# A change to a kernel

A Trainium2 kernel in raw Bass. Each change is traced through the code before it is run; then its result is given, and at the end why.

## The inputs

From the reference program:

~~~python
D_MODEL = 1024
BATCH = 1
SEQ = 256
DEPTH = 1
GDN_HEADS = 8
GDN_HEAD_DIM = 128
GDN_WIDTH = GDN_HEADS * GDN_HEAD_DIM
SSD_HEADS = 16
SSD_HEAD_DIM = 64
SSD_WIDTH = SSD_HEADS * SSD_HEAD_DIM
SSD_GROUPS = 2
SSD_STATE = 128
BC_WIDTH = SSD_GROUPS * SSD_STATE
MIX_WIDTH = GDN_WIDTH + SSD_WIDTH
CONV_K = 7
CHUNK = 64
N_EXPERTS = 16
EXPERT_FF = 512
EC_FACTOR = 2
EPS = 1e-6
DT_MIN = 1e-3
DT_MAX = 0.1
CONV_CH = 3 * GDN_WIDTH + SSD_WIDTH + 2 * BC_WIDTH
GATE_CH = GDN_WIDTH + SSD_WIDTH
SCALAR_CH = 4 * GDN_HEADS + 2 * SSD_HEADS
PROJ_OUT = CONV_CH + GATE_CH + SCALAR_CH
F32 = jnp.float32
DEPTH_2 = 2
BLOCK = 128
NEG = -1e30
MLA_HEADS = 8
MLA_Q_RANK = 256
MLA_KV_RANK = 128
MLA_NOPE = 64
MLA_ROPE = 32
MLA_V = 64
MLA_WIDTH = MLA_HEADS * MLA_V
ROPE_THETA = 10000.0
SWA_HEADS = 8
SWA_KV_HEADS = 2
SWA_GROUP = SWA_HEADS // SWA_KV_HEADS
SWA_HEAD_DIM = 64
SWA_WINDOW = 128
SWA_WIDTH = SWA_HEADS * SWA_HEAD_DIM
SWA_KV_WIDTH = SWA_KV_HEADS * SWA_HEAD_DIM
N_BRANCH = 3
def setup_inputs(seed=0):
    out = dict(first_inputs(seed))
    for name, value in second_inputs(seed + 1).items():
        if name != "x":
            out[name + "_2"] = value
    return out
def setup_inputs(seed=0):
    import zlib
    import numpy as np
    out = dict(_drawn_inputs(seed))
    spreads = {}
    factors = {'conv_b': 3.408,
     'gdn_norm_w': 4.728,
     'ssd_D': 5.606,
     'ssd_norm_w': 3.967,
     'norm2_w': 3.921,
     'b_ada_2': 2.773,
     'g_q_2': 8.0,
     'g_kv_2': 3.103,
     'sink_2': 28.578,
     'lam_k1_2': 8.0,
     'lam_k2_2': 19.842,
     'lam_q2_2': 2.817,
     'g_sub_2': 3.165}
    for name, (base, spread) in spreads.items():
        noise = np.random.default_rng([zlib.crc32(name.encode()), seed]).standard_normal(out[name].shape)
        drawn = base * np.exp(spread * noise) if base else spread * noise
        out[name] = __import__('jax').numpy.asarray(drawn.astype(out[name].dtype))
    for name, factor in factors.items():
        out[name] = (out[name] * factor).astype(out[name].dtype)
    return out
~~~

## The kernel

This version passes the check below. Parts that the changes do not touch are left out, as marked.

~~~python
import math
from contextlib import ExitStack
import concourse.bass as bass
from concourse import mybir
import numpy as np
P = 128
F32 = mybir.dt.float32
F32R = mybir.dt.float32r
ALU = mybir.AluOpType
ACT = mybir.ActivationFunctionType
AX_X = mybir.AxisListType.X
EPS = 1e-6
T = 256
# ... lines 14 to 16 left out
GH, GD = 8, 128
# ... lines 18 to 20 left out
CONV_CH = 3 * GH * GD + SH * SP_ + 2 * SG * P
CT = CONV_CH // P
GATE_CH = GH * GD + SH * SP_
# ... lines 24 to 46 left out
BLK = 4096
RING = 5
COLW = 512
# ... lines 50 to 53 left out
V_GPRE = 3 * P + CT
V_GQ = V_GPRE + L2 * DK
V_GKV = V_GQ + L2 * 2
V_BADA = V_CB + CT
MODS = 3 * DK
V_GSUB = V_BADA + L2 * MODS
V_C = V_GSUB + L2
class Steps:
    def __init__(self, sem, names):
        self.sem, self.names, self.n = sem, names.split(), 0
    def at(self, name, r=0):
        return r * len(self.names) + self.names.index(name) + 1
    def one(self, name):
        due = self.names[self.n % len(self.names)]
        assert due == name, (due, name)
        self.n += 1
        return 1
def t5_bucket(rel):
    nb = BUCKETS // 2
    exact = nb // 2
    n = np.abs(rel)
    nf = np.maximum(n, 1).astype(np.float32)
    large = exact + (np.log(nf / np.float32(exact)) / np.float32(math.log(MAX_DIST / exact))
                     * np.float32(nb - exact)).astype(np.int32)
    return np.where(rel > 0, nb, 0) + np.where(n < exact, n, np.minimum(large, nb - 1))
LEVELS = (5, 6)
def constants_mixer():
    i = np.arange(P)
    row, col = i[:, None], i[None, :]
    eye = np.eye(P)
    parts = [eye, np.ones((P, P)), col >= row, col <= row,
             np.where(col >= row, 0.0, NEG), np.where(col <= row, 0.0, NEG)]
    for b in LEVELS:
        m = np.where((row // (2 << b) == col // (2 << b)) & (row // (1 << b) % 2 == 1)
                     & (col // (1 << b) % 2 == 0), -1.0, eye)
        parts += [m, m.T]
    parts += [row // SQ == col // SQ]
    return np.stack(parts, 1).astype(np.float32)
def constants_experts():
    return np.broadcast_to(np.arange(1, CAP + 1, dtype=np.float32), (P, CAP)).copy()
def constants_attention():
    pos = np.arange(T, dtype=np.float32)
    inv = np.float32(10000.0) ** (-np.arange(0, ROPE, 2, dtype=np.float32) / np.float32(ROPE))
    ang = (pos[:, None] * inv[None, :]).astype(np.float32)
    cs = np.concatenate([np.cos(ang), np.sin(ang)], 1).astype(np.float32)
    cs = cs.reshape(TT, P, ROPE).transpose(1, 0, 2).reshape(P, TT * ROPE)
    ex = np.eye(P, dtype=np.float32)[::-1]
    rel = np.arange(RELS) - (T - 1)
    hot = np.zeros((P, 2 * T), np.float32)
    hot[t5_bucket(rel), np.arange(RELS)] = 1
    far = np.zeros((P, 2 * T), np.float32)
    far[:HS, :RELS] = np.where(np.abs(rel) <= WINDOW, 0, NEG)
    return np.concatenate([cs, ex, hot, far], 1).astype(np.float32)
LAM_INIT = [0.8 - 0.6 * math.exp(-0.3 * l) for l in range(L2)]
SCALE_M = float(QK_M) ** -0.5
def stream_plan():
    plan = [("w_in", 0, 0, DK, n * COLW, COLW) for n in range((CONV_CH + GATE_CH) // COLW)]
    for l in range(L2):
        plan += [("w_ada_2", l, 0, DK, n * COLW, COLW) for n in range(3 * D // COLW)]
    for k in range(0, MT, DK):
        plan += [("w_out", 0, k, DK, half * COLW, COLW) for half in range(2)]
    for g in range(NE // EG):
        for e in range(g * EG, (g + 1) * EG, 2):
            plan += [(w, (e, e + 1), k, DK // 2, 0, FF) for w in ("w_gate", "w_up") for k in (0, DK // 2)]
        for e in range(g * EG, (g + 1) * EG, 2):
            plan += [("w_down", (e, e + 1), k, FF // P // 2, 0, D) for k in (0, FF // P // 2)]
    for l in range(L2):
        for b in range(3):
            section = [("w_in_2", l, 0, DK, c0, n) for c0, n in SECTIONS[b]]
            plan += section if b == 0 else section[1:]
            gate = [("w_in_2", l, 0, DK, GATES0 + b * D + c * COLW, COLW) for c in range(2)]
            latent = [("w_uq_2", l, 0, RQ // P, 0, HM * QK_M), ("w_ukv_2", l, 0, RKV // P, 0, HM * (NOPE + VM))]
            plan += gate[0:1] + latent + gate[1:] if b == 0 else gate
            if b < 2:
                plan.append(("w_in_2", l, 0, DK, *SECTIONS[b + 1][0]))
            plan.append((("w_o_mla_2", "w_o_swa_2", "w_o_diff_2")[b], l, 0, BRANCH // P, 0, D))
        plan += [("w_out_2", l, 0, DK, half * COLW, COLW) for half in range(2)]
    return plan
SPLIT = ("w_in_2", "w_o_mla_2", "w_o_swa_2", "w_o_diff_2", "w_out_2")
SECTIONS = [[(0, 512), (512, 416)], [(928, 512), (1440, 256), (1696, 512)],
            [(2208, 512), (2720, 512), (3232, 512), (3744, 512)]]
GATES0 = 4256
def hybrid_kernel(nc, A, out, scratch):
    plan = stream_plan()
# ... lines 138 to 144 stand in the diff
            return ctx.enter_context(nc.semaphore(name))
        def sb(name, *dims, where=None):
            return (where or ctx).enter_context(nc.sbuf_tensor(name, [P, *dims], F32))
        def twin(name, *dims, where=None):
            with ExitStack() as first:
                a = sb(name, *dims, where=first)
            return a, (where or ctx).enter_context(nc.sbuf_tensor(name + "_r", [P, *dims], F32R))
        bank = [ctx.enter_context(nc.psum_tensor(f"bank{i}", [P, 512], F32)) for i in range(8)]
        ring, ring_r = zip(*[twin(f"ring{i}", BLK) for i in range(RING - 1)])
        with ExitStack() as first:
            ring += (sb(f"ring{RING - 1}", BLK, where=first),)
        with ExitStack() as first:
            hq_r = first.enter_context(nc.sbuf_tensor("hq_r", [P, 2, HI], F32R))
        qkT = sb("qkT", 2 * HM, T)
        w_hi, w_hi_r = zip(*[twin(f"w_hi{i}", HI) for i in range(2)])
        xres = sb("xres", TT, D)
        xT, xT_r = twin("xT", DK, T)
        cols = sb("cols", 4 * P)
        eye = sb("eye", P)
        small = sb("small", 64)
        ccol = sb("ccol", DK)
        modc = sb("modc", L2 * MODS)
        g_sub = sb("g_sub", L2)
        one32 = sb("one32", 1)
        w_r = sb("w_r", DK, NE)
        slots = sb("slots", CAP)
        n2_rows = sb("n2_rows", DK)
        with ExitStack() as st:
            tri = sb("tri", 6 + 2 * len(LEVELS) + 1, P, where=st)
            nmask_r, eye_r = (st.enter_context(nc.sbuf_tensor(n, [P, k, P], F32R)) for n, k in (("nmask_r", 4), ("eye_r", 1)))
# ... lines 175 to 181 stand in the diff
            sa = sb("sa", TT, NSB, where=st)
            sl = sb("sl", TT, NSB, where=st)
            dt = sb("dt", TT, NSB, where=st)
            g = sb("g", TT, NSC, where=st)
            gc = sb("gc", TT, NSC, where=st)
            neg_eg = sb("neg_eg", TT, NSC, where=st)
            eg = sb("eg", TT, NSC, where=st)
            ed = sb("ed", TT, NSC, where=st)
            beta = sb("beta", TT, 2 * GH, where=st)
            nbias = sb("nbias", TT, 2 * GH, where=st)
            bed = sb("bed", TT, 2 * GH, where=st)
# ... lines 193 to 198 stand in the diff
                wscal = sb("wscal", DK, SCAL, where=s2)
                acc = sb("acc", 4, T, where=s2)
                raw = sb("raw", 4, T + CONV_K - 1, where=s2)
            with ExitStack() as s2:
                gates = sb("gates", TT, GATE_CH, where=s2)
            xn = w_hi[0][:].rearrange("p (t d) -> p t d", t=TT)
            knat = w_hi[0][:].rearrange("p (t d) -> p t d", t=TT)
            vnat = w_hi[1][:].rearrange("p (t d) -> p t d", t=TT)
            free = cT[:, VT0:BT0, :].rearrange("p a n -> p (a n)")
            def tiles(lo, n):
                return free[:, lo * P:(lo + n) * P].rearrange("p (i n) -> p i n", i=n)
            def four(v, lo):
                return v[:, lo:lo + 4 * P].rearrange("p (i n) -> p i n", i=4)
            LT = ring[2][:].rearrange("p (h i n) -> p h i n", h=GH, i=4)
            qkd = ring[3][:].rearrange("p (h i n) -> p h i n", h=GH, i=4)
            nsq = [ring[3][:, i * 512:(i + 1) * 512] for i in range(8)]
            work4 = ring[RING - 1][:]
            E = [four(work4, 512 * i) for i in range(2)]
            prod, Uin, Uraw = work4[:, 0:2048], work4[:, 2048:3072], work4[:, 3072:4096]
            V, T1 = late_all[:].rearrange("p a n -> p (a n)")[:, 512:1536], late_all[:].rearrange("p a n -> p (a n)")[:, 1536:1792]
            G, U, Xf, Yf = ([four(work4, 1024 * i + 512 * s) for s in range(2)] for i in range(4))
            Yc, Xc = [free[:, i * 1024:(i + 1) * 1024].rearrange("p (h c d n) -> p h c d n", h=GH, c=TT, d=2) for i in range(2)]
            X, Y = ([four(free, 2048 + 1024 * i + 512 * s) for s in range(2)] for i in range(2))
            QS, R = [G[s][:, 0:2] for s in range(2)], [G[s][:, 2:4] for s in range(2)]
            cbm = tiles(0, 8).rearrange("p (g c d) n -> p g c d n", g=SG, c=TT)
            df = [t.rearrange("p (d j) n -> p d j n", d=2) for t in (tiles(8, 8), ring[2][:, 0:1024].rearrange("p (i n) -> p i n", i=8))]
            tm = [t.rearrange("p (d j) n -> p d j n", d=2) for t in (tiles(16, 8), ring[2][:, 1024:2048].rearrange("p (i n) -> p i n", i=8))]
            xw = [cT[:, KT0 + 2 * i:KT0 + 2 * i + 2, :].rearrange("p a n -> p (a n)") for i in range(4)]
            hst = [free[:, (24 + 4 * i) * P:(28 + 4 * i) * P] for i in range(2)]
            yint = late
            onat = knat
            ynat = vnat
            mixT = cT[:, 0:MT, :]
        post = ctx.enter_context(ExitStack())
# ... lines 233 to 238 stand in the diff
        with ExitStack() as st:
            xn2, xn2_r = twin("xn2", TT, D, where=st)
            with ExitStack() as s2:
                xn2_hi = s2.enter_context(nc.sbuf_tensor("xn2_hi", [P, TT, D], F32R))
            hid = sb("hid", 2, FF, where=st)
            hidT = sb("hidT", 2, FF, where=st)
            f_norm = sb("f_norm", D, where=st)
            aff = sb("aff", TT, NE, where=st)
            affT = sb("affT", T, where=st)
            work = sb("work", T, where=st)
            best = sb("best", 8, where=st)
            seqs = sb("seqs", T, where=st)
            ones_t = sb("ones_t", T, where=st)
            posn = sb("posn", TT, NE, where=st)
            sel = w_hi_r[0][:, 0:TT * NE * CAP].rearrange("p (t n) -> p t n", t=TT)
            selw = w_hi[0][:, TT * NE * CAP:2 * TT * NE * CAP].rearrange("p (t n) -> p t n", t=TT)
            rel_c = w_hi[1][:, 0:P + 4 * T]
            table = w_hi[1][:, P + 4 * T:P + 6 * T]
            xsT = sb("xsT", DK, NE * CAP, where=st)
            selwT = sb("selwT", NE // EG, T, where=st)
            strips = sb("strips", HS + HD, BIAS_W, where=st)
            ysb = strips[:].rearrange("p h n -> p (h n)")[:, 0:NE // EG * D].rearrange("p (g n) -> p g n", g=NE // EG)
            relb = sb("relb", HS + HD, where=st)
            lam = sb("lam", 4, L2, DD, where=st)
            lsum = sb("lsum", 2, L2, where=st)
            stat = sb("stat", 16, where=st)
            assert nc.sbuf_bytes_remaining > 0
        with ExitStack() as st:
            y = sb("y", TT, D, where=st)
            xn3 = y
            z = [sb(f"z{i}", TT, BRANCH, where=st) for i in range(2)]
            with ExitStack() as first:
                hp_r = first.enter_context(nc.sbuf_tensor("hp_r", [P, HI], F32R))
            prob = sb("prob", 2, 2, T, where=st)
            probT = sb("probT", 2, 512, where=st)
            oa = sb("oa", TT, BRANCH, where=st)
            oT, oT_r = twin("oT", BRANCH // P, T, where=st)
            oT_hi, xT_hi = (st.enter_context(nc.sbuf_tensor(n, [P, k, T], F32R)) for n, k in (("oT_hi", BRANCH // P), ("xT_hi", DK)))
            tmp = sb("tmp", 2, 512, where=st)
            nmx = sb("nmx", 2, 2, where=st)
            smx = sb("smx", TT, HS, where=st)
            ssum = sb("ssum", TT, HS, where=st)
            rr = sb("rr", TT, HS, where=st)
            krt = sb("krt", TT, ROPE, where=st)
            stat3 = sb("stat3", 16, where=st)
            with ExitStack() as first:
                hg_r = first.enter_context(nc.sbuf_tensor("hg_r", [P, HI], F32R))
            gs = sb("gs", TT, D, where=st)
            qm, kf = [v[:].rearrange("p t d -> p (t d)")[:, 0:TT * HM * QK_M].rearrange("p (t n) -> p t n", t=TT) for v in (y, gs)]
            with ExitStack() as s2:
                cqkv = oa[:].rearrange("p t d -> p (t d)")[:, 0:TT * (RQ + RKV + ROPE)].rearrange("p (t n) -> p t n", t=TT)
                cqT = oT[:, 0:3, :]
                kvm = sb("kvm", TT, HM * (NOPE + VM), where=s2)
                qmT, kmT = qkT[:, 0:HM], qkT[:, HM:2 * HM]
            with ExitStack() as s2:
                qbT = sb("qbT", 4, T, where=s2)
                kbT = sb("kbT", 2, T, where=s2)
                vb = sb("vb", TT, KVS * DS, where=s2)
                qcT, kcT = qkT[:, 0:HD], qkT[:, HD:2 * HD]
                vc = qkT[:, 2 * HD:3 * HD].rearrange("p a n -> p (a n)").rearrange("p (t n) -> p t n", t=TT)
            assert nc.sbuf_bytes_remaining > 0
        TRI = dict(ones=tri[:, 1, :], fw=tri[:, 2, :], bw=tri[:, 3, :])
        gmask = {b: tri[:, 6 + 2 * i:8 + 2 * i, :] for i, b in enumerate(LEVELS)}
        own = tri[:, 6 + 2 * len(LEVELS), :]
        blocks, inverses = (nc.dram_tensor(n, (P, SQ * SQ), F32, kind="Internal").ap() for n in ("blocks", "inverses"))
# ... lines 304 to 310 stand in the diff
            + [("conv_w", V_CW + i * P, i * V_CW_TILE * CT, min(V_CW_TILE, CONV_K - i * V_CW_TILE) * CT) for i in range(3)] \
            + [("b_ada_2", V_BADA, 0, L2 * MODS), ("g_sub_2", V_GSUB, 0, L2), ("c_2", V_C, 0, DK)] \
            + [("g_pre_2", V_GPRE, 0, L2 * DK), ("g_q_2", V_GQ, 0, L2 * 2), ("g_kv_2", V_GKV, 0, L2)]
        N_ROWS = len(ROW_LOADS)
        ROWS_IN = [V_C + DK, V_CW_TILE * CT, V_CW_TILE * CT, V_GKV + L2 - 3 * P]
        N_SMALL = 1 + 2 * 2 + 1
        def parts(block):
            name, i, k0, nk, c0, n = block
            if isinstance(i, tuple):
                return [A[name][0, e].rearrange("(p k) n -> p (k n)", p=P)[:, k0 * n:(k0 + nk) * n] for e in i]
            return [A[name][i].rearrange("(k p) n -> p k n", p=P)[:, k0:k0 + nk, c0:c0 + n]]
        def arrived(n):
            return 16 * sum(len(parts(plan[m])) for m in range(n + 1) if slot[m] == slot[n])
        def block_free(n):
            if plan[n][0] in SPLIT:
                return hi_read, max(h for h, part in enumerate(parts_of) if part[0] == n) + 1
            return used, sum(block[0] not in SPLIT for block in plan[:n + 1])
        hi_done, lo_done = Steps(sem("hi_done"), "piece"), Steps(sem("lo_done"), "piece")
        hi_read = sem("hi_read")
        hi_home, home_of = [], {}
        for h, (n, i, m) in enumerate(parts_of):
            name, l, _, _, c0, w = plan[n]
            if name == "w_in_2" and l and (c0, w) == SECTIONS[0][0]:
                home = ("g", "p")[i]
            elif name == "w_in_2" and (c0, w) == SECTIONS[0][1] or name == "w_out_2" and c0 == 0:
                home = ("q0", "q1")[i]
            else:
                home = ("w0", "w1")[sum(v[0] in ("w0", "w1") for v in hi_home) % 2]
            hi_home.append((home, home_of.get(home)))
            home_of[home] = h
        homes = dict(w0=w_hi_r[0][:], w1=w_hi_r[1][:], q0=hq_r[:, 0, :], q1=hq_r[:, 1, :], g=hg_r[:], p=hp_r[:])
        def part_views(h):
            n, i, m = parts_of[h]
            nk, w = plan[n][3], plan[n][5]
            return [v[slot[n]][:, 0:nk * w].rearrange("p (k n) -> p k n", k=nk)[:, :, i * w // m:(i + 1) * w // m]
                    for v in (ring, ring_r)] + [homes[hi_home[h][0]][:, 0:nk * w // m].rearrange("p (k n) -> p k n", k=nk)]
        def piece(q):
            return [v[:, q % 2 * v.shape[1] // 2:(q % 2 + 1) * v.shape[1] // 2] for v in part_views(q // 2)]
        act_chain, dve_chain, pool_chain = sem("act_chain"), sem("dve_chain"), sem("pool_chain")
        front_pe = Steps(sem("front_pe"), "cols x0 x1 x2 x3 scal cs")
        front_act = Steps(sem("front_act"), "rms n0 n1 n2 n3 n4 n5 n6 n7 beta eg ed")
        front_dve = Steps(sem("front_dve"), "cols xn0 xn1 g gc done")
        masks_in = sem("masks_in")
        margins, front_sz, front_sl = sem("margins"), sem("front_sz"), sem("front_sl")
        conv_pe = Steps(sem("conv_pe"), "pair")
        conv_in = Steps(sem("conv_in"), "copy")
        conv_tap0 = Steps(sem("conv_tap0"), "tap0")
        conv_dve = Steps(sem("conv_dve"), "tile")
        conv_pool = Steps(sem("conv_pool"), "tile")
        conv_out = Steps(sem("conv_out"), "tile")
        gate_pe = Steps(sem("gate_pe"), "block")
        gate_act = Steps(sem("gate_act"), "block")
        norm_sq = Steps(sem("norm_sq"), "pair")
        norm_pe = Steps(sem("norm_pe"), "pair")
        norm_act = Steps(sem("norm_act"), "pair")
        norm_dve = Steps(sem("norm_dve"), "pair")
        nat_pe = Steps(sem("nat_pe"), "bank")
        nat_out = Steps(sem("nat_out"), "bank")
        NAT = [(vnat, VT0, t, q) for t in range(TT) for q in range(2)] \
            + [(xnat, XT0, t, q) for t in range(TT) for q in range(2)] \
            + [(bnat, BT0, 0, 0)] \
            + [(knat, KT0, t, q) for t in range(TT) for q in range(2)]
        kq_pe, e_act, lt_dve = Steps(sem("kq_pe"), "kq decay"), Steps(sem("e_act"), "E"), Steps(sem("lt_dve"), "LT qkd")
        blocks_out, blocks_in, inv_out, inv_in = map(sem, ("blocks_out", "blocks_in", "inv_out", "inv_in"))
        lt_pool = Steps(sem("lt_pool"), "diagonal")
        inv_dve = Steps(sem("inv_dve"), "V XY")
        gdn_pool = [Steps(sem(f"gdn_pool{s}"), "X Y") for s in range(2)]
        gdn_pe = [Steps(sem(f"gdn_pe{s}"), "P5 X5 Y5 P6 Y6 u S K2 Q2 u2 o") for s in range(2)]
        gdn_dve = [Steps(sem(f"gdn_dve{s}"), "G5 Y5 G6 us r u2 o") for s in range(2)]
        gdn_act = [Steps(sem(f"gdn_act{s}"), "X5 Y6 u S Q2") for s in range(2)]
        ssd_decay_pe = Steps(sem("ssd_decay_pe"), "decay")
        ssd_y_pe = Steps(sem("ssd_y_pe"), "y")
        ssd_dif_dve = Steps(sem("ssd_dif_dve"), "dif")
        ssd_min_pool = Steps(sem("ssd_min_pool"), "unit")
        ssd_dx_pool = Steps(sem("ssd_dx_pool"), "chunk")
        ssd_tm_dve = Steps(sem("ssd_tm_dve"), "tm")
        ssdo_dve, ssdy_dve = Steps(sem("ssdo_dve"), "unit"), Steps(sem("ssdy_dve"), "state")
        ssd_act = Steps(sem("ssd_act"), "exp")
        ssdh_pe = Steps(sem("ssdh_pe"), "cb")
        ssdh_dve = Steps(sem("ssdh_dve"), "cbm")
# ... lines 391 to 400 left out
        mixT_pe = Steps(sem("mixT_pe"), "bank")
# ... lines 402 to 410 left out
        rt_act = Steps(sem("rt_act"), "rms n0 n1 n2 n3 exp affT")
# ... lines 412 to 423 left out
        ln_act = Steps(sem("ln_act"), "n0 n1 n2 n3")
# ... lines 425 to 477 left out
        def conv_mine(pool):
            return [n for n in range(CT) if (n % 4 == 3 and n < CT - 1) == pool]
        def tap(n, j):
            c = V_CW + j // V_CW_TILE * P + j % V_CW_TILE * CT + n
# ... lines 482 to 484 left out
        def _(sp):
# ... lines 486 to 497 left out
            for n, (name, _, _, nk, _, w) in enumerate(plan):
                if slot[n] in slot[:n]:
                    sp.wait_ge(*block_free(max(m for m in range(n) if slot[m] == slot[n])))
                if n == n1:
                    sp.wait_ge(mix_ssd.sem, 1)
                for i, src in enumerate(parts(plan[n])):
                    dst = ring[slot[n]][:, i * nk * w:(i + 1) * nk * w]
                    if not isinstance(plan[n][1], tuple):
                        dst = dst.rearrange("p (k n) -> p k n", k=nk)
                    sp.dma_start(dst, src).then_inc(landed[slot[n]], 16)
# ... lines 508 to 521 left out
        def _(pe):
            taken = [0]
            def take(name):
                n = taken[0]
                taken[0] += 1
                got, _, _, nk, _, w = plan[n]
                assert got == name, (got, name)
                nk *= len(parts(plan[n]))
                pe.wait_ge(landed[slot[n]], arrived(n))
                return ring[slot[n]][:, 0:nk * w].rearrange("p (k n) -> p k n", k=nk)
# ... lines 532 to 537 left out
            def take_split(name):
                n = taken[0]
                taken[0] += 1
                assert plan[n][0] == name and parts_of[part[0]][:2] == (n, 0), (plan[n], name)
# ... lines 542 to 623 left out
            def kq_decay(h):
                if h == 0:
                    pe.wait_ge(conv_in.sem, CT)
# ... lines 627 to 630 left out
                for c in range(TT):
                    kc = cT[:, KT0 + h, c * P:(c + 1) * P]
                    mm(bank[h % 2][:, c * P:(c + 1) * P], kc, kc)
                    last = mm(bank[h % 2][:, (2 + c) * P:(3 + c) * P], kc, cT[:, QT0 + h, c * P:(c + 1) * P])
# ... lines 635 to 644 left out
            def nat_bank(i):
                dst, t0, t, q = NAT[i]
                b = i % 4
                if i == 0:
                    pe.wait_ge(conv_out.sem, CT)
# ... lines 650 to 653 left out
                for j in range(4):
                    k, tt = (t0 + 4 * q + j, t) if t0 != BT0 else (t0 + j % 2, j // 2)
                    last = tr(bank[b][:, j * P:(j + 1) * P], cT[:, k, tt * P:(tt + 1) * P])
# ... lines 657 to 696 left out
            for r in range(GH // 2):
# ... lines 698 to 750 left out
                    last.then_inc(p_.sem, p_.one("S"))
                for s in range(2):
                    h = 2 * r + s
                    p_, d_, a_ = gdn_pe[s], gdn_dve[s], gdn_act[s]
                    pe.wait_ge(a_.sem, a_.at("S", r))
                    for i, (c, d) in enumerate(SECOND):
                        last = mm(q4(B_[s], i), cT[:, KT0 + h, c * P:(c + 1) * P], LT[:, h, 2 + i, :])
                    last.then_inc(p_.sem, p_.one("K2"))
                    for i, (c, d) in enumerate(SECOND):
                        last = mm(q4(D_[s], i), cT[:, QT0 + h, c * P:(c + 1) * P], LT[:, h, 2 + i, :])
# ... lines 761 to 779 left out
            for gi in range(SG):
                for c in range(TT):
                    last = mm(q4(bank[0], 2 * gi + c), cT[:, BT0 + gi, c * P:(c + 1) * P], cT[:, CT0 + gi, c * P:(c + 1) * P])
# ... lines 783 to 806 left out
            for u in range(8):
# ... lines 808 to 815 left out
                else:
                    pe.wait_ge(ssds_act.sem, v + 1)
                    mm(bank[7][:], cT[:, CT0 + v // 2, (1 - sd) * P:(2 - sd) * P], hst[v % 2]
# ... lines 819 to 1226 left out
        def _(act):
# ... lines 1228 to 1232 left out
            def f(o, i, fn, scale=1.0, bias=0.0, **kw):
                return nc.scalar.activation(o, i, fn, scale=scale, bias=bias, **kw)
            def split_hi(h, most=99):
                for q in range(hi_done.n, min(2 * h + 2, 2 * len(parts_of), hi_done.n + most)):
                    n = parts_of[q // 2][0]
                    raw_, _, hi = piece(q)
                    if q % 2 == 0:
                        act.wait_ge(landed[slot[n]], arrived(n))
# ... lines 1241 to 1243 left out
                        elif home == "q0":
                            act.wait_ge(*block_free(max(m for m in range(n2) if slot[m] == RING - 1)))
                        if plan[n][0] == "w_out_2" and home == "q0":
                            act.wait_ge(un_V.sem, 8 * (3 * plan[n][1] + 3))
                        if home == "g":
                            act.wait_ge(bo_dve.sem, 12 * plan[n][1])
                    f(hi, raw_, ACT.Copy).then_inc(hi_done.sem, hi_done.one("piece"))
            def rms(ssq, r, n):
                return f(r, ssq, ACT.Sqrt, scale=1.0 / n, bias=EPS)
# ... lines 1253 to 1271 left out
            f(sl[:], sa[:], ACT.Ln, bias=1.0).then_inc(front_sl, 1)
            def conv_silu(n):
# ... lines 1274 to 1277 left out
                f(cT[:, n, :], acc[:, n % 4, :], ACT.Silu).then_inc(conv_out.sem, 1)
            def squares(i):
                act.wait_ge(conv_out.sem, 2 * i + 2)
                f(nsq[i], cT[:, 2 * i:2 * i + 2, :].rearrange("p a n -> p (a n)"), ACT.Square).then_inc(norm_sq.sem, 1)
            def inverse_norms(i0):
                for i in range(i0, i0 + 4):
                    act.wait_ge(norm_pe.sem, i + 1)
                    n = GD if i < 4 else 1
                    last = f(nsq[i], bank[4 + i % 4][:], ACT.Ln, scale=float(n), bias=EPS * n)
# ... lines 1287 to 1290 left out
            for n in range(CT):
# ... lines 1292 to 1299 left out
                f(acc[:, i, :], raw[:, i, 0:T], ACT.Identity, scale=cols[:, V_CW + n:V_CW + n + 1],
                  bias=cols[:, V_CB + n:V_CB + n + 1]).then_inc(conv_tap0.sem, 1)
# ... lines 1302 to 1311 left out
            for n in range(CT - 3, CT):
# ... lines 1313 to 1326 left out
            for h in range(GH):
# ... lines 1328 to 1330 left out
                for c in range(TT):
                    for d in range(2):
                        i = 2 * c + d
                        last = f(E[h % 2][:, i, :], bank[2 + h % 2][:, i * P:(i + 1) * P], ACT.Exp,
                                 bias=nbias[:, c, d * GH + h:d * GH + h + 1])
# ... lines 1336 to 1365 left out
                    act.wait_ge(p_.sem, p_.at("S", r))
                    f(LT[:, h, 2:4, :], bank[3 * s][:, 0:2 * P].rearrange("p (i n) -> p i n", i=2), ACT.Copy
                      ).then_inc(a_.sem, a_.one("S"))
# ... lines 1369 to 1376 left out
            for t in range(TT):
                for h in range(GH):
                    last = f(cT[:, h, t * P:(t + 1) * P], onat[:, t, h * GD:(h + 1) * GD], ACT.Square,
# ... lines 1380 to 1382 left out
            link(f(r_, r_, ACT.Ln, scale=1.0 / GD, bias=EPS))
# ... lines 1384 to 1428 left out
            def bias_out(h):
                act.wait_ge(pre_pe.sem, pre_pe.at(f"b{h}"))
                f(bias[:, h, :], bank[3 + 3 * (h % 2)][:, 0:BIAS_W], ACT.Copy).then_inc(pre_act.sem, pre_act.one(f"b{h}"))
# ... lines 1432 to 1464 left out
            def ln_copies(l, t):
                for i in range(2):
                    act.wait_ge(ln_pe.sem, ln_pe.at(f"x{2 * t + i}", l))
                    for j in range(4):
                        k = 4 * i + j
                        last = f(xT[:, k, t * P:(t + 1) * P], bank[2 * t + i][:, j * P:(j + 1) * P], ACT.Identity,
                                 scale=s_col[:, l, k:k + 1], bias=modc[:, l * MODS + k:l * MODS + k + 1])
# ... lines 1472 to 1482 left out
            for l in range(L2):
                for b in range(3):
# ... lines 1485 to 1549 left out
                    for it in range(UNITS + 1):
                        if it < UNITS:
# ... lines 1552 to 1557 left out
                            for m in range(2):
                                src = bank[u % 2][:, m * T:(m + 1) * T] if b == 0 else prob[:, u % 2, m, :]
                                last = f(prob[:, u % 2, m, :], src, ACT.Exp, scale=SCALE_M if b == 0 else 1.0,
                                         bias=nmx[:, u % 2, m:m + 1], accum_out=ssum[:, t, 2 * i + m:2 * i + m + 1])
# ... lines 1562 to 1602 left out
                for t in range(TT):
                    for half in range(2):
# ... lines 1605 to 1607 left out
                        if half == 0:
                            link(f(stat3[:, c:c + 1], stat3[:, c:c + 1], ACT.Identity, scale=1.0 / D, bias=EPS))
                    f(stat3[:, 12 + t:13 + t], stat3[:, c + 1:c + 2], ACT.Sqrt, scale=1.0 / D, bias=stat3[:, c:c + 1]
# ... lines 1611 to 1621 left out
        def _(dve):
# ... lines 1623 to 1676 left out
            def normed(i):
                dve.wait_ge(norm_act.sem, i + 1)
                v = cT[:, 2 * i:2 * i + 2, :]
# ... lines 1680 to 1854 left out
            sq = cT[:, KT0:KT0 + DK, :].rearrange("p (c a) n -> p c (a n)", c=TT)
# ... lines 1856 to 1992 left out
            for l in range(L2):
                for b in range(3):
# ... lines 1995 to 2020 left out
                    def maxima(u):
# ... lines 2022 to 2027 left out
                        if b:
# ... lines 2029 to 2031 left out
                            bv = bias[:, 2 * i:2 * i + 2, w0:w0 + T] if b == 1 else \
                                bias[:, HS + i:HS + i + 1, w0:w0 + T].to_broadcast([P, 2, T])
# ... lines 2034 to 2268 left out
~~~

## The check

Each version is built for the chip and then run in the instruction-level simulator with its race detector on. The run must end, and the outputs must be finite and agree with the reference within bounds. A version can fail by a data race, a semaphore race, a deadlock, NaN or inf, wrong values, a read of memory that it has not written, or a refusal by the build. The simulator fills memory that was never written with NaN and refuses most reads of bytes that still belong to an earlier tile.

## Change 1, to the kernel above

~~~diff
--- before.py
+++ after.py
@@ -138,7 +138,7 @@
     parts_of = [(n, i, -(-k * w // HI)) for n, (name, _, _, k, _, w) in enumerate(plan) if name in SPLIT
                 for i in range(-(-k * w // HI))]
     n1, n2 = (next(n for n, block in enumerate(plan) if block[0] == name) for name in ("w_gate", "w_in_2"))
-    slot = [n % 2 if n < n1 else (n - n1 + 2) % RING if n < n2 else (n - n2) % (RING - 1) for n in range(len(plan))]
+    slot = [n % 2 if n < n1 else RING if n == n1 else (n - n1 + 1) % RING if n < n2 else (n - n2) % (RING - 1) for n in range(len(plan))]
     ctx = ExitStack()
     with ctx:
         def sem(name):
@@ -175,7 +175,6 @@
             brow = sb("brow", NSC, where=st)
             arow = sb("arow", NSC, where=st)
             drow = sb("drow", SH, where=st)
-            cT = sb("cT", CT, T, where=st)
             xnat = sb("xnat", TT, SH * SP_, where=st)
             bnat = sb("bnat", TT, SG * P, where=st)
             sz = sb("sz", TT, NSB, where=st)
@@ -193,6 +192,7 @@
             dted = sb("dted", TT, NSC, where=st)
             ntmp = sb("ntmp", 2, 512, where=st)
             late_all = sb("late", 4, 512, where=st)
+            cT = sb("cT", CT, T, where=st)
             late = [late_all[:, i, :] for i in range(4)]
             with ExitStack() as s2:
                 rows = sb("rows", 4, P, where=s2)
@@ -233,6 +233,7 @@
         rot = sb("rot", TT, ROPE, where=post)
         g_post = sb("g_post", L2, D, where=post)
         bias = sb("bias", HS + HD, BIAS_W, where=post)
+        ring += (bias[:].rearrange("p h n -> p (h n)"),)
         s_col = sb("s_col", L2, DK, where=post)
         sink = sb("sink", L2, HS, where=post)
         nlam = sb("nlam", L2, where=post)
@@ -304,7 +305,7 @@
         def block_rows(v, d, q):
             return bass.AP(tensor=v.tensor, offset=(d * 64 + q * 16) * SQ * SQ, ap=[[SQ, SQ], [SQ * SQ, GH * TT], [1, SQ]])
         load_x, load_eye, load_tri, load_rows, load_small = map(sem, ("load_x", "load_eye", "load_tri", "load_rows", "load_small"))
-        landed = [sem(f"landed{i}") for i in range(RING)]
+        landed = [sem(f"landed{i}") for i in range(RING + 1)]
         used = sem("used")
         ROW_LOADS = [("norm1_w", V_N1, 0, DK), ("norm2_w", V_N2, 0, DK), ("ssd_norm_w", V_SSD, 0, DK),
                      ("gdn_norm_w", V_GDN, 0, 1), ("conv_b", V_CB, 0, CT)] \
~~~

### Trace

1. The hunks in order:
   - `slot` sends block n1 (first `w_gate`) to index 5 and later expert blocks to `(n - n1 + 1) % RING`.
   - `cT` leaves its place before `xnat`.
   - `cT` now stands after `late_all`.
   - `ring` gains element 5, a flat view of `bias`.
   - `landed` gets six semaphores.

2. Shape. An expert block is two parts of 4*512 = 2048 floats, 4096 in all. `bias` has HS+HD heads of BIAS_W. `constants_attention` and the slices `w0:w0 + T` suggest 12*384 = 4608, although those constants are left out. The block fits, stays on 128 partitions and is fp32. `dst` slices an access pattern instead of a tensor, which is legal. `ring_r[5]` would not exist, but `part_views` indexes only SPLIT blocks, whose slots are 0..3.

3. Slots by hand. The expert blocks number 4*(8+4) = 48.
   - Old i=0,1,2,3,4: slots 2,3,4,0,1. New: 5,2,3,4,0.
   - New i=24: slot 0. New i=47: slot 3.
   - Does any reused slot lack a wait? `if slot[n] in slot[:n]` computes the predecessor from the new list, and slot 5 is never reused.
   - `arrived` for n1 gives 32, matching two DMAs of 16 on `landed[5]`. No other in-flight stream shares that semaphore, so a full count means landed data, as the Trainium skill's DMA page requires.

4. First use of slots 2, 3 and 4. They hold `LT`, `qkd` and `work4` in the mixer. `sp.wait_ge(mix_ssd.sem, 1)` still stands at n1, ahead of n1+1..n1+3 on the same SP sequencer, so their issue remains behind it.

5. What does slot 5 overwrite? Post and mixer stacks start at one address. `rot` is 64 floats and `g_post` 2048, so `bias` starts at 2112 and block n1 covers 2112..6208. In the mixer, tri is 1408, nmask_r 512 and eye_r 128, reaching 2048. NSC is left out; 48 gives arow's tail, drow, then xnat from 2160. xnat (2048), bnat (512), the small tables and part of ntmp cover the rest. late starts near 6928 and cT near 8976.

6. Would mixT be hit? It is cT tiles 0..15, now about 8976..13072, outside the block. With the old order it was 2160..6256 and the block would have struck it. The move therefore serves the new prefetch. The last readers of xnat, the gate tables and ntmp relative to mix_ssd are left out; its name places it after the SSD result was formed.

7. The move also changes who lies under the expert stack. xn2 is about 6762..8810; hid and hidT, over the closed xn2_hi, reach 10858; f_norm reaches 11882. Those last ones now share bytes with mixT, where formerly they met upper cT and xnat. Values derived from the output projection follow its matmuls. The waits before f_norm's load and the seqs/ones_t fills are left out and remain a risk.

8. Can `bias_out` spoil the weights? It writes `bias[:, h, :]` after `act.wait_ge(pre_pe.sem, pre_pe.at(f"b{h}"))`. If PE issues b0 after reading block n1, in-order matmul completion closes it. PE's call order is left out, so this is not shown to fail.

9. ACT's `q0` home waits on `block_free` of the last slot-4 block. Formerly that was i=47; now (i+1)%5 = 4 gives i=43. Is that too early? hq_r aliases ring4, because both were allocated at the same address in closed stacks. The last ring4 content is block 43, so waiting for its use protects exactly those bytes.

10. The refill at n2 shifts too. n2..n2+3 take slots 0..3, whose last expert blocks are 44, 45, 46, 47 instead of 43..46. Block 44 is the last group's first `w_down`. A cycle would need ACT to demand n2's landing before its final work for hidT. The call sites of `split_hi` are left out; nothing printed shows that cycle.

11. Space. The mixer stack holds the same tensors in another order, and no buffer is new, so the peak does not grow apart from one semaphore.

12. Weighing. Slot, count and alias arithmetic all close, with the constants that are left out taken as assumed. The riskiest new access is the DMA of block n1 into `bias`, closed toward the mixer by `sp.wait_ge(mix_ssd.sem, 1)` with cT moved clear, and toward `bias_out` only by pre_pe order. A data race there or in mixT's new neighbours is the main alternative, and a deadlock at step 10 the second. The forecast is a pass, held with little margin.

Verdict before the run: it passes the check (chance of passing: 54 in 100).

### Result

The version passed the check. It also gave the right result on a Trainium2 chip.

## Why change 1 passed

A near version failed with a data race:

~~~text
RaceCondition: Single-core race (core 0)
WRITE(bias) without proper synchronization with prior op WRITE(cT) which is Activation instruction #300, but this WRITE is only synchronized with Activation instructions through #299. The current op is SDMA packets on HWDGE queue of SP (qSPDynamicHW) engines 0,1,2,3,4,5,6,7,8,9,10,11,12,13,14,15 (#56 on engine 0).
Prior Instruction I-7485 : ACT Activation wait:S[mixT_pe]>=5 out=[dt.float32@cT_set+2048:[[9216, 128], [1, 256]]] in=[dt.float32@bank0_set:[[512, 128], [1, 256]], 0, dt.float32@cols_set+16:[[512, 128], [1, 1]], 0] func=ActivationFunctionType.Copy 
[cut]
~~~

From that version to this one:

~~~diff
--- before.py
+++ after.py
@@ -176,5 +176,4 @@
             arow = sb("arow", NSC, where=st)
             drow = sb("drow", SH, where=st)
-            cT = sb("cT", CT, T, where=st)
             xnat = sb("xnat", TT, SH * SP_, where=st)
             bnat = sb("bnat", TT, SG * P, where=st)
@@ -194,4 +193,5 @@
             ntmp = sb("ntmp", 2, 512, where=st)
             late_all = sb("late", 4, 512, where=st)
+            cT = sb("cT", CT, T, where=st)
             late = [late_all[:, i, :] for i in range(4)]
             with ExitStack() as s2:
~~~

The riskiest access is the DMA of block n1 into `ring[5]`, a view of `bias`. SP issues it after only `sp.wait_ge(mix_ssd.sem, 1)`, while the mixer's final copies into `mixT = cT[:, 0:MT, :]` are still to come. What keeps it right is `cT = sb("cT", CT, T, where=st)` standing after `late_all`.

Counting in floats per partition and ignoring padding, `rot` (64) and `g_post` (2048) put the block at 2112..6208. With `cT` before `xnat`, and NSC taken as 48, mixT would lie at 2160..6256.

The near version differs only in that order. Its message names exactly this pair: WRITE(bias) by SP's DMA against the ACT write `cT_set+2048`, which is mixT tile 8, gated by `mixT_pe>=5`. The DMA was ordered only through Activation #299, and that copy is #300. In the passing order mixT falls above the block, so those copies no longer touch the block's bytes.

The rule comes from the message: a write needs an ordering after each earlier access to its bytes, and the wait on `mix_ssd` does not give one for the final mixT copies. In the kernel before the change block n1 went to ring slot 2, apart from `cT`.

The trace in hindsight. Step 6 decided it: it placed mixT clear of the block and showed that the old order would be struck, as the near message confirms. The slots, the 48 blocks, the predecessors 43 to 47 and the 1408 + 512 + 128 sum recount correctly. 

Step 2 inferred BIAS_W, step 5 took NSC as 48 and placed `late` from unprinted widths, and steps 6 to 8 and 10 left last readers, expert-stack waits, PE order and `split_hi` calls open. The pass settles those doubts for the simulator: no race between `bias_out` and the weights, none over mixT's new neighbours, and no deadlock. The right result on the chip agrees, without proving every ordering there.

To carry over. When a prefetch is moved earlier into memory shared with a previous phase, compare its byte range with every access, read or write, of that phase that the awaited semaphore does not cover, and check whether a reordered allocation moves those accesses clear of it.
